# A change to a kernel

A Trainium2 kernel in raw Bass. Each change is traced through the code before it is run; then its result is given, and at the end why.

## The inputs

From the reference program:

~~~python
D_MODEL = 1024
BATCH = 1
SEQ = 512
DEPTH = 1
N_META = 16
GRID_W = 64
Q_BLOCK = 128
ROPE_THETA = 10000.0
MLA_HEADS = 4
Q_LORA = 256
KV_LORA = 128
NOPE_DIM = 128
ROPE_DIM = 64
V_DIM = 128
QK_DIM = NOPE_DIM + ROPE_DIM
GQA_HEADS = 4
GQA_KV_HEADS = 2
GQA_DIM = 128
AXIAL_HALF = GQA_DIM // 2
MLA_WIDTH = MLA_HEADS * V_DIM
GQA_WIDTH = GQA_HEADS * GQA_DIM
MIX_WIDTH = MLA_WIDTH + GQA_WIDTH
IN_SPLITS = (Q_LORA, KV_LORA, ROPE_DIM, GQA_HEADS * GQA_DIM, GQA_KV_HEADS * GQA_DIM, GQA_KV_HEADS * GQA_DIM)
IN_COLS = sum(IN_SPLITS)
IN_OFFSETS = tuple(int(o) for o in np.cumsum(IN_SPLITS)[:-1])
N_EXPERTS = 32
TOP_K = 4
D_FF = D_MODEL
SWIGLU_LIMIT = 7.0
SWIGLU_ALPHA = 1.702
RMS_EPS = 1e-6
LN_EPS = 1e-5
DEEPNORM_ALPHA = (2.0 * DEPTH) ** 0.25
DEEPNORM_BETA = (8.0 * DEPTH) ** -0.25
CHUNK = 64
N_PREV_CHUNKS = 8
BAND = (N_PREV_CHUNKS + 1) * CHUNK
HEAD_DIM = 64
H_A = 8
H_B = 4
V_DIM_B = 2 * HEAD_DIM
W_A = H_A * HEAD_DIM
QK_B = H_B * 2 * HEAD_DIM
REL_CLIP = 128
def setup_inputs(seed=0):
    out = dict(first_inputs(seed))
    for name, value in second_inputs(seed + 1).items():
        if name != "x":
            out[name + "_2"] = value
    return out
def setup_inputs(seed=0):
    import zlib
    import numpy as np
    out = dict(_drawn_inputs(seed))
    spreads = {}
    factors = {'b_router': 3.862,
     'b_gate_up': 8.0,
     'b_down': 5.836,
     'b_gate_2': 6.491,
     'rel_bias_2': 3.876,
     'lambda_q1_2': 8.0,
     'lambda_k1_2': 8.0,
     'lambda_q2_2': 64.0,
     'lambda_k2_2': 51.616,
     'subln_g_2': 5.459,
     'ln1_b_2': 2.712,
     'ln2_b_2': 2.797}
    for name, (base, spread) in spreads.items():
        noise = np.random.default_rng([zlib.crc32(name.encode()), seed]).standard_normal(out[name].shape)
        drawn = base * np.exp(spread * noise) if base else spread * noise
        out[name] = __import__('jax').numpy.asarray(drawn.astype(out[name].dtype))
    for name, factor in factors.items():
        out[name] = (out[name] * factor).astype(out[name].dtype)
    return out
~~~

## The kernel

This version passes the check below. Parts that the changes do not touch are left out, as marked.

~~~python
import math
from contextlib import ExitStack
import concourse.bass as bass
from concourse import mybir
F32 = mybir.dt.float32
I32 = mybir.dt.int32
U32 = mybir.dt.uint32
F32R = mybir.dt.float32r
ALU = mybir.AluOpType
ACT = mybir.ActivationFunctionType
AX = mybir.AxisListType
P = 128
D = 1024
KD = D // P
S = 512
NT = S // P
META = 16
# ... lines 18 to 25 left out
E, TOPK = 32, 4
T = 128
EMBED_ORDER = (4, 0, 1, 2, 3)
XTRA = (S * TOPK - E) // T
ITEMS = E + XTRA
LAST = E - 1
OVER = ITEMS + 1 - LAST
# ... lines 33 to 39 left out
SW = 4096
NW, NH = 3, 2
PIECES = 4
# ... lines 43 to 47 left out
DH = 64
# ... lines 49 to 53 left out
TWO_PI_PARTS = (6.28125, 0.0019350051879882812, 3.0199160695e-07)
CHAINS = {
# ... lines 56 to 62 stand in the diff
    "scores_psum": [("s_psum", 32), ("sa_psum", 32), ("sb_psum", 32)],
    "probs_psum": [("pT_psum", 32), ("pTa_psum", 32), ("pTb_psum", 16)],
# ... lines 65 to 73 left out
    "std_act": [("o_std", 2), ("ob_std", 1)],
    "ln_var": [("ln0_var", 5)] + [(f"ln{n}_var", 4) for n in range(1, 5)],
# ... lines 76 to 82 stand in the diff
    "inv_dve": [("inv", 32), ("inva", 16), ("b_inv", 16)],
# ... lines 84 to 92 stand in the diff
    "added": [("pos_in", 16)],
    "places_dve": [("placed", 4)],
# ... lines 95 to 108 left out
def build(nc, A, out):
    ctx = ExitStack()
    with ctx:
# ... lines 112 to 117 left out
        sem = Sems()
# ... lines 119 to 122 left out
        PS = ctx.enter_context(nc.psum_tensor("PS", [P, 8, 512], F32))
# ... lines 124 to 137 left out
        meta_i = sb("meta_i", [1, 32], I32)
        tl_i = sb("tl_i", [P, ITEMS + 1], I32)
        tl_c = sb("tl_c", [P, 1], I32)
        to_i = sb("to_i", [P, ITEMS + 1], I32)
        to_c = sb("to_c", [P, 1], I32)
        xs = sb("xs", [P, 720])
        ident, permG, permB, triu, ones = (cm[:, i, :] for i in range(5))
        EPS_LN, EPS_1, EPS_2, INV, SGN = (colc[:, i:i + 1] for i in range(5))
        TOKID1, PAD1, PMOD = colc[:, 6:10], colc[:, 10:11], colc[:, 11:12]
        def v(at, *shape, parts=P, of=act):
            n = 1
            for x in shape:
                n *= x
            a = of[0:parts, at:at + n]
            if len(shape) == 2:
                a = a.rearrange("p (a b) -> p a b", a=shape[0])
            if len(shape) == 3:
                a = a.rearrange("p (a b c) -> p a b c", a=shape[0], b=shape[1])
            return a
# ... lines 157 to 190 left out
        H1 = ring[:, 20480:24576].rearrange("p (t d) -> p t d", t=NT)
# ... lines 192 to 195 left out
        RT = 25600
# ... lines 197 to 202 left out
        gate = v(RT + 864, NT, TOPK)
        gsum = v(RT + 880, NT)
        grec = v(RT + 884, NT)
        rankp = v(RT + 888, NT * TOPK)
        slotf = v(RT + 904, NT * TOPK)
        itemf = v(RT + 920, NT * TOPK)
        cntc = v(RT + 936, 1, parts=E)
        xc = v(RT + 937, 1, parts=E)
        prec = v(RT + 938, 1, parts=E)
        xt2 = v(RT + 939, 3, parts=E)
        Fm = v(RT + 942, 32, parts=E)
        last_at = v(RT + 974, 1)
# ... lines 215 to 226 stand in the diff
        iotas = v(11776, P)
        GT = part(5120, NT, P, parts=3 * E)
        Gf3 = part(5744, NT, 3 * E)
        bd3 = part(3072, D, parts=3 * E)
        bd = v(4096, D, parts=3 * E)
# ... lines 232 to 234 left out
        yb = v(3072, D)
        aThi, aTlo = part(4096, 2, 4 * T), part(5120, 2, 4 * T)
        bias2 = part(6144, 2 * D)
        bgu = v(0, 2 * D, parts=2 * E)
        xThi, xTlo = part(8192, KD, T), part(9216, KD, T)
        xg = v(10240, D)
        selall = v(11264, ITEMS + 1)
        sel = part(11312, P)
        slot_gate = v(11440, ITEMS + 1)
# ... lines 244 to 307 left out
        def past(name, value):
            on, base = BASE.get(name, (name, 0))
            return sem[on], base + value
        def signal(name, by=1):
            given[name] = given.get(name, 0) + by
            return sem[BASE.get(name, (name, 0))[0]]
        def latest(name):
            return past(name, given[name])
        def put(name, b):
            on = signal(name)
            where[name, given[name]] = b
            return on
        def bank_of(name, n):
            return PS[:, where[name, n], :]
        @block.tensor
        def _(eng):
# ... lines 324 to 328 left out
            def mm(o, lhsT, rhs, first=True, last=True, **kw):
                return eng.matmul(o, lhsT, rhs, start=first, stop=last, **kw)
# ... lines 331 to 529 left out
            def project(g, t):
                eng.wait_ge(*past("oT_out", NT * g + t + 1))
                rows = slice(t * P, (t + 1) * P)
                for hf in range(2):
                    n, cols = 8 * g + 2 * t + hf, slice(hf * 512, (hf + 1) * 512)
# ... lines 535 to 556 left out
            def take(b, name, value):
                eng.wait_ge(*free[b])
                free[b] = past(name, value)
            def ranks(t):
                b = (5, 3, 4, 5)[t]
                take(b, "first_hot", 2 * t + 1)
                for s_ in range(t + 1):
                    if s_ == t:
                        eng.wait_ge(*past("tile_routed", 3 * t + 3))
                    ins = mm(PS[:, b, 0:E], triu if s_ == t else ones, Mm[:, s_, :], s_ == 0, s_ == t)
                ins.then_inc(put("rank_psum", b), 1)
            ranks(0)
            cur[0] = 0
            turn_tile(NT - 1)
# ... lines 571 to 595 stand in the diff
                eng.wait_ge(*past("token_hot", t + 1))
                for j in range(TOPK):
                    ins = mm(PS[:, 4, 0:2 * E], OHs[:, TOPK * t + j, :], listing[:, TOPK * t + j, :], t + j == 0,
                             t + j == NT + TOPK - 2)
            ins.then_inc(put("list_psum", 4), 1)
            def prefixes():
                eng.wait_ge(*past("extras", 1))
                take(5, "prefix_out", 2)
                mm(PS[:, 5, 0:E + 1], xc.to_broadcast([E, P]), triu[0:E, 0:E + 1])
                mm(PS[0:E, 5, 64:65], triu[0:E, 0:E], xc).then_inc(put("prefix_psum", 5), 1)
            def turn_gates():
                eng.wait_ge(*past("gates_split", 1))
                take(4, "gT_out", 1)
                for t in range(NT):
                    ins = eng.transpose(PS[0:3 * E, 4, t * P:(t + 1) * P], Gf3[:, t, :].bitcast(F32), ident)
                ins.then_inc(put("gT_psum", 4), 1)
            def extras_of():
                eng.wait_ge(*past("extra_of", 1))
# ... lines 614 to 631 stand in the diff
                                        gb[:, hh, :].rearrange("s (m j) -> s j m", j=4)[:, j, :], ident)
                ins.then_inc(sem[f"act_turned{hh}"], 1)
            eng.sem_inc(sem["down_used"], 4)
            def bf3(banks, lhs, c, kk, first, last, place=None, halves=range(2)):
                hi = W1hi[c % CS if place is None else place]
# ... lines 637 to 644 left out
            def base(n):
                t, hf = n // 2, n % 2
                if n == 0:
                    eng.wait_ge(*past("gT_out", 1))
# ... lines 649 to 651 left out
                mm(PS[:, b, :], GT[:, t, :], bd3[:, hf * 512:(hf + 1) * 512]).then_inc(put("base_psum", b), 1)
            def bias(hh, first):
                for n in range(2):
                    cols = slice((2 * hh + n) * 512, (2 * hh + n + 1) * 512)
                    ins = mm(PS[:, 2 * hh + n, :], sel, bias2[:, cols], first, not first)
                return ins
            def first_gate_up():
# ... lines 659 to 661 left out
                for c in range(8):
                    hh = c // 4
                    if c == 4:
                        eng.wait_ge(*past("bias_lo", 2))
# ... lines 666 to 670 left out
                    if c == 3:
                        eng.wait_ge(sem["sel_ready"], 1)
                        eng.wait_ge(*past("bias_lo", 1))
                        eng.wait_ge(*past("bias_padded", 1))
# ... lines 675 to 680 left out
                    if c >= 4:
                        base(2 * c - 8)
# ... lines 683 to 689 stand in the diff
                    eng.wait_ge(sem[f"lin_sat{hh}"], i)
                    eng.wait_ge(sem[f"glu_act{hh}"], i)
                    bias(hh, True)
                    for c in range(4 * hh, 4 * hh + 4):
                        eng.wait_ge(sem["low"], count_high(i, c))
                        for kk in range(2):
# ... lines 696 to 705 stand in the diff
                turn_rows()
            def turn_gated(i, hh):
# ... lines 708 to 710 left out
            def down(i):
                eng.wait_ge(sem["down_free"], i)
                for hh in range(2):
                    eng.wait_ge(sem[f"aT_low{hh}"], i)
                    for c in range(8 + 2 * hh, 10 + 2 * hh):
                        eng.wait_ge(sem["low"], count_high(i, c))
                        for kk in range(2):
                            j = 2 * (c % 2) + kk
                            ins = bf3(4, (aThi[:, hh, j * T:(j + 1) * T], aTlo[:, hh, j * T:(j + 1) * T]), c, kk,
                                      hh == 0 and j == 0, hh == 1 and j == 3)
                        ins.then_inc(sem["down_used"], 1)
                        if c == 10:
                            turn_gated(i, 0)
                turn_gated(i, 1)
            def last_gate_up(i, hh):
                eng.wait_ge(sem[f"lin_sat{hh}"], i)
                eng.wait_ge(sem[f"glu_act{hh}"], i)
                for n in range(2):
                    cols = slice((2 * hh + n) * 512, (2 * hh + n + 1) * 512)
                    mm(PS[:, 2 * hh + n, :], sel, bias2[:, cols], True, False)
                for c in range(4 * hh, 4 * hh + 4):
                    eng.wait_ge(sem["low"], count_last(i, "gate_up", c))
                    for kk in range(2):
                        k = 2 * (c % 4) + kk
                        ins = bf3(2 * hh, (xThi[:, k, :], xTlo[:, k, :]), c, kk, False, k == KD - 1,
                                  place_last("gate_up", c))
# ... lines 737 to 739 left out
                return bf3(4, (aThi[:, hh, j * T:(j + 1) * T], aTlo[:, hh, j * T:(j + 1) * T]), c, kk,
                           hh == 0 and j == 0, hh == 1 and j == 3, place_last(kind, c), **kw)
# ... lines 742 to 752 stand in the diff
            n_extra = eng.value_load(meta_i[0:1, 17:18], min_val=0, max_val=XTRA)
            with eng.Fori(0, XTRA) as o:
                with eng.If(o < n_extra):
                    gate_up(o + LAST)
                    down(o + LAST)
            final = n_extra + LAST
# ... lines 759 to 761 left out
            eng.wait_ge(sem["down_free"], final)
# ... lines 763 to 772 left out
            eng.wait_ge(sem["down_free"], final + 1)
# ... lines 774 to 873 left out
            def scores_a(q):
# ... lines 875 to 879 left out
                for e in range(2):
                    rows = slice(DH * e, DH * (e + 1))
# ... lines 882 to 1064 left out
        def _(eng):
# ... lines 1066 to 1142 left out
            n_extra = eng.value_load(meta_i[0:1, 17:18], min_val=0, max_val=XTRA)
# ... lines 1144 to 1203 left out
        def _(eng):
# ... lines 1205 to 1217 left out
            def centre(n):
                t = EMBED_ORDER[n]
                rows = P if t < NT else META
# ... lines 1221 to 1223 left out
            for n, t in enumerate(EMBED_ORDER):
                rows = P if t < NT else META
# ... lines 1226 to 1359 left out
            eng.wait_ge(*past("mix_psum", 16))
            def gate_exp(t):
                eng.wait_ge(*past("tile_routed", 3 * t + 2))
                A_(gate[:, t, :], v8[:, t, 0:TOPK], ACT.Exp, bias=grec[:, t:t + 1],
                          accum_out=gsum[:, t:t + 1]).then_inc(signal("gate_exp"), 1)
# ... lines 1365 to 1369 left out
            A_(small[:, 44:46], small[:, 42:44], ACT.Exp).then_inc(signal("lam_exp"), 1)
            eng.wait_ge(*past("logits_psum", NT))
            for t in range(NT):
                eng.wait_ge(*past("tile_routed", 3 * t + 3))
                A_(listing[:, TOPK * t:TOPK * (t + 1), 0:E], OH[:, TOPK * t:TOPK * (t + 1), :], ACT.Copy,
                   scale=TOKID1[:, t:t + 1]).then_inc(signal("token_hot"), 1)
            eng.wait_ge(*past("bias_one", 1))
            for hh in range(2):
# ... lines 1378 to 1389 stand in the diff
            def sigmoid(i, hh, again=True):
                eng.wait_ge(sem["gate_up_used"], 8 * i + (4 * hh + 4))
                if again:
                    eng.wait_ge(sem[f"glu_act{hh}"], i)
                gate_up = PS[:, 2 * hh:2 * hh + 2, :].rearrange("s b (m e) -> s b m e", e=2)
                A_(sg[:, hh, :].rearrange("s (b m) -> s b m", b=2), gate_up[:, :, :, 0], ACT.Sigmoid,
                   scale=1.702).then_inc(sem[f"sig_done{hh}"], 1)
            def act_high(i, hh):
                eng.wait_ge(sem[f"act_turned{hh}"], i)
                A_(aThi[:, hh, :], PS[:, 6 + hh, :], ACT.Copy).then_inc(sem[f"aT_high{hh}"], 1)
            def take_product(i):
                eng.wait_ge(sem["down_used"], 4 * i)
                eng.wait_ge(sem["added"], 16 * i - 16)
                A_(yb, PS[:, 4:6, :].rearrange("p a b -> p (a b)"), ACT.Copy,
                   scale=slot_gate[:, bass.ds(i - 2, 1)]).then_inc(sem["down_free"], 1)
            eng.sem_inc(sem["down_free"], 1)
            def item(i, second=False):
                if not second:
                    chunk_high(i, 0)
                chunk_high(i, 1)
                act_high(i, 0)
                chunk_high(i, 2)
                chunk_high(i, 3)
                act_high(i, 1)
                if not second:
                    take_product(i)
                for c in range(4, 8):
                    chunk_high(i, c)
                sigmoid(i, 0)
                for c in range(8, CH):
                    chunk_high(i, c)
                sigmoid(i, 1)
                rows_high(i + 1)
            eng.wait_ge(*past("prefix_psum", 1))
            A_(prefix, bank_of("prefix_psum", 1)[:, 0:E + 1], ACT.Copy).then_inc(signal("prefix_out"), 1)
            A_(prec, bank_of("prefix_psum", 1)[0:E, 64:65], ACT.Copy).then_inc(signal("prefix_out"), 1)
            chunk_high(0, 6, first=True)
            eng.wait_ge(*past("router_in", 80))
            eng.wait_ge(*past("list_psum", 1))
            A_(bd3, bd, ACT.Copy).then_inc(signal("bd_high"), 1)
            eng.wait_ge(*past("gated", 1))
# ... lines 1431 to 1440 stand in the diff
            item(1, second=True)
            with eng.Fori(2, LAST) as i:
                item(i)
            eng.wait_ge(sem["meta_ready"], 1)
            n_extra = eng.value_load(meta_i[0:1, 17:18], min_val=0, max_val=XTRA)
            with eng.Fori(0, XTRA) as o:
                with eng.If(o < n_extra):
                    item(o + LAST)
# ... lines 1449 to 1484 left out
            def split_piece(n, m):
                cols = slice(m * SW // PIECES, (m + 1) * SW // PIECES)
# ... lines 1487 to 1502 left out
            for m in range(PIECES):
                cols = slice(m * SW // PIECES, (m + 1) * SW // PIECES)
# ... lines 1505 to 1645 left out
            for t in range(NT):
                ln_std(4, t + 1, t)
                for hf in range(2):
                    cols = slice(hf * 512, (hf + 1) * 512)
# ... lines 1650 to 1653 left out
        def _(eng):
            ts, tt, stt = eng.tensor_scalar, eng.tensor_tensor, eng.scalar_tensor_tensor
# ... lines 1656 to 1690 left out
            def centring(n):
                t = EMBED_ORDER[n]
                rows = P if t < NT else META
# ... lines 1694 to 1729 left out
            def square(j):
                xs, _, need = job(j)
# ... lines 1732 to 1734 left out
                for m, x in enumerate(xs):
                    w = x.shape[1]
                    tok = tt(sqb[:, j % 2, m * S:m * S + w], x, x, ALU.mult)
                    if m == len(xs) - 1:
                        tok.then_inc(signal("squared"), 1)
            def scale(j):
                xs, gs, _ = job(j)
# ... lines 1742 to 1807 left out
            def take_heads(g, t):
                n, rows = NT * g + t + 1, slice(t * P, (t + 1) * P)
# ... lines 1810 to 1898 left out
            def first_hot(t):
                eng.wait_ge(*past("rank_psum", t + 1))
                eng.tensor_copy(R2[:, t, :], bank_of("rank_psum", t + 1)[:, 0:E]).then_inc(
                    signal("first_hot"), 1)
# ... lines 1903 to 1920 left out
            eng.tensor_reduce(rankp, picked, AX.X, ALU.add).then_inc(signal("dve_step"), 1)
# ... lines 1922 to 1931 left out
            def base(n):
# ... lines 1933 to 1935 left out
                stt(x, x, ALPHA, bank_of("base_psum", n + 1), ALU.mult, ALU.add).then_inc(signal("based"), 1)
            def swiglu(i, hh, again=True):
                eng.wait_ge(sem[f"sig_done{hh}"], i + 1)
                gate_up = PS[:, 2 * hh:2 * hh + 2, :].rearrange("s b (m e) -> s b m e", e=2)
# ... lines 1940 to 1947 left out
                stt(gb[:, hh, :], gb[:, hh, :], GLU_TOP, lb[:, hh, :], ALU.min, ALU.mult).then_inc(
                    sem[f"a_ready{hh}"], 1)
            def act_low(i, hh):
                eng.wait_ge(sem[f"aT_high{hh}"], i)
                tt(aTlo[:, hh, :], PS[:, 6 + hh, :], aThi[:, hh, :].bitcast(F32), ALU.subtract).then_inc(
                    sem[f"aT_low{hh}"], 1)
            def list_items():
                listed = bank_of("list_psum", 1)
                ts(pad, listed[:, 0:LAST], 0.0, PAD1, ALU.is_equal, ALU.mult).then_inc(signal("dve_step"), 1)
                eng.wait_ge(*latest("dve_step"))
# ... lines 1958 to 1964 stand in the diff
                ts(meta_i[0:1, 1:18], of[0:1, 0:17], float(LAST), None, ALU.min).then_inc(signal("over_named"), 1)
                ts(selall[:, LAST:ITEMS], of[:, 0:XTRA + 1], float(LAST), PMOD, ALU.min, ALU.is_equal).then_inc(
# ... lines 1967 to 1989 stand in the diff
                chunk_low(i, 2)
                chunk_low(i, 3)
                act_low(i, 1)
                for c in range(4, 8):
                    chunk_low(i, c)
# ... lines 1995 to 2002 stand in the diff
                chunk_low(0, c)
            swiglu(0, 0, again=False)
# ... lines 2005 to 2010 left out
            eng.wait_ge(*past("lam_exp", 1))
            tt(lamn, small[:, 45:46], small[:, 44:45], ALU.subtract).then_inc(signal("dve_step"), 1)
# ... lines 2013 to 2016 left out
            base(6)
# ... lines 2018 to 2025 stand in the diff
            with eng.Fori(0, XTRA) as o:
                with eng.If(o < n_extra):
                    item(o + LAST)
            final = n_extra + LAST
            def last_low(kind, c):
                eng.wait_ge(sem["high"], count_last(final, kind, c))
                tt(W1lo[c], W1[c], W1hi[place_last(kind, c)].bitcast(F32), ALU.subtract).then_inc(sem["low"], 1)
# ... lines 2033 to 2048 left out
            eng.tensor_copy(place_of, tl_c[:, :]).then_inc(signal("dve_step"), 1)
# ... lines 2050 to 2057 left out
            def split_piece(n, m):
                cols = slice(m * SW // PIECES, (m + 1) * SW // PIECES)
# ... lines 2060 to 2069 left out
            def low_product(n):
                eng.wait_ge(*past("y_hi", n + 1))
                cols = slice(n * 512, (n + 1) * 512)
# ... lines 2073 to 2104 left out
                eng.tensor_reduce(small[:, 32:34], e, AX.X, ALU.max).then_inc(signal("dve_step"), 1)
# ... lines 2106 to 2171 left out
            def heads_low(g, tiles=range(NT)):
                for t in tiles:
                    rows = o2_rows(t, g)
# ... lines 2175 to 2251 left out
        def _(eng):
# ... lines 2253 to 2303 left out
            eng.tensor_copy(maskb, hank.bitcast(I32)).then_inc(signal("pool_step"), 1)
# ... lines 2305 to 2318 left out
            eng.iota(iotas, [[1, P]], base=0, channel_multiplier=0, allow_small_or_imprecise_dtypes=True).then_inc(
                signal("iotas_in"), 1)
            eng.wait_ge(*latest("iotas_in"))
            eng.wait_ge(*past("sines", 2))
# ... lines 2323 to 2328 left out
            ts(selall[:, 0:LAST], iotas[:, 0:LAST], PMOD, None, ALU.is_equal).then_inc(signal("sel_made"), 1)
            eng.wait_ge(*latest("sel_made"))
            eng.tensor_copy(sel, selall[:, 0:1].to_broadcast([P, P])).then_inc(sem["sel_ready"], 1)
            eng.wait_ge(*past("bias_in", 32))
            up = bgu.rearrange("e (m t) -> e m t", t=2)[:, :, 1]
            ts(up, up, 1.0, None, ALU.add).then_inc(signal("bias_one"), 1)
            eng.wait_ge(*latest("bias_one"))
# ... lines 2336 to 2348 stand in the diff
            eng.wait_ge(*latest("pool_step"))
            tt(xc, xt2[:, 0:1], xt2[:, 1:2], ALU.add).then_inc(signal("pool_step"), 1)
            eng.wait_ge(*latest("pool_step"))
            tt(xc, xc, xt2[:, 2:3], ALU.add).then_inc(signal("extras"), 1)
            for t in range(NT):
                eng.wait_ge(*past(f"h1_{t}_out", 16))
            eng.wait_ge(*past("tokens_listed", 1))
            def gather(n):
                eng.sem_inc(sem["pool_passed"], 1)
                eng.tensor_copy(tl_c[:, :], tl_i[:, bass.ds(n, 1)]).then_inc(sem["rows_named"], 1)
                eng.wait_ge(sem["rows_named"], n)
                eng.sem_inc(sem["pool_passed"], 1)
# ... lines 2361 to 2366 stand in the diff
                    sem["sel_ready"], 1)
# ... lines 2368 to 2372 left out
            def count_past():
                eng.wait_ge(*past("prefix_out", 2))
                eng.tensor_copy(Fm[:, 16:17], xc).then_inc(signal("pool_step"), 1)
                tt(prec, prec, xc, ALU.add).then_inc(signal("pool_step"), 1)
                eng.wait_ge(*latest("pool_step"))
                ts(Fm[:, 0:16], iotas[0:E, 0:16], prec, None, ALU.is_ge).then_inc(signal("extra_of"), 1)
                ts(first_item, prefix[:, 0:E], float(LAST), None, ALU.add).then_inc(signal("pool_step"), 1)
                ts(last_at, prefix[:, E:E + 1], float(LAST), None, ALU.add).then_inc(signal("pool_step"), 1)
                eng.wait_ge(*latest("pool_step"))
                ts(first_item[:, LAST:E], first_item[:, LAST:E], last_at, -1.0, ALU.subtract, ALU.add).then_inc(
                    signal("pool_step"), 1)
                ts(beyond, R2, float(T), None, ALU.is_ge).then_inc(signal("pool_step"), 1)
                ts(more_past, R2, float(2 * T), None, ALU.is_ge).then_inc(signal("pool_step"), 1)
                eng.wait_ge(*latest("pool_step"))
                tt(tiles_past, beyond, more_past, ALU.add).then_inc(signal("pool_step"), 1)
# ... lines 2388 to 2390 left out
                tt(tiles_past, tiles_past, more_past, ALU.add).then_inc(signal("pool_step"), 1)
                tt(beyond, beyond, across(first_item), ALU.mult).then_inc(signal("pool_step"), 1)
                eng.wait_ge(*latest("pool_step"))
                tt(beyond, beyond, tiles_past, ALU.add).then_inc(signal("pool_step"), 1)
                ts(more_past, tiles_past, -float(T), None, ALU.mult).then_inc(signal("pool_step"), 1)
                eng.wait_ge(*latest("pool_step"))
                tt(more_past, more_past, R2, ALU.add).then_inc(signal("pool_step"), 1)
                ts(beyond[:, :, 0:LAST], beyond[:, :, 0:LAST], -1.0, None, ALU.add).then_inc(signal("pool_step"), 1)
                ts(beyond[:, :, LAST:E], beyond[:, :, LAST:E], last_at, None, ALU.add).then_inc(signal("pool_step"), 1)
                eng.wait_ge(*latest("pool_step"))
            def pick(x, to):
                for t in range(NT):
                    chosen = slice(TOPK * t, TOPK * (t + 1))
                    tt(picked[:, chosen, :], OH[:, chosen, :], x[:, t:t + 1, :].to_broadcast([P, TOPK, E]),
                       ALU.mult).then_inc(signal("pool_step"), 1)
                eng.wait_ge(*latest("pool_step"))
                n = E // 2
                while n > 1:
                    tt(picked[:, :, 0:n], picked[:, :, 0:n], picked[:, :, n:2 * n], ALU.add).then_inc(
                        signal("pool_step"), 1)
                    eng.wait_ge(*latest("pool_step"))
                    n //= 2
                tt(to.rearrange("p (k o) -> p k o", o=1), picked[:, :, 0:1], picked[:, :, 1:2], ALU.add).then_inc(
# ... lines 2414 to 2442 stand in the diff
                eng.tensor_copy(to_c[:, :], to_i[:, bass.ds(i - 2, 1)]).then_inc(sem["places_named"], 1)
                eng.wait_ge(sem["places_named"], i - 1)
# ... lines 2445 to 2453 stand in the diff
            def item(i):
                next_rows(i)
# ... lines 2456 to 2474 stand in the diff
            with eng.Fori(0, XTRA) as o:
                with eng.If(o < n_extra):
                    item(o + LAST)
            final = n_extra + LAST
            add_product(final)
            eng.wait_ge(sem["rows_in"], 16 * final)
            eng.sem_inc(sem["pool_passed"], 1)
            eng.tensor_copy(tl_c[:, :], to_i[:, bass.ds(final, 1)]).then_inc(sem["last_named"], 1)
            add_product(final + 1)
# ... lines 2484 to 2524 left out
def constants():
# ... lines 2526 to 2538 left out
    cols = np.zeros((P, 16), f)
# ... lines 2540 to 2542 left out
    cols[rot, 3] = inv[d[rot] % 8]
    cols[rot, 4] = np.where(d[rot] < 8, -1.0, 1.0)
# ... lines 2545 to 2583 left out
~~~

## The check

Each version is built for the chip and then run in the instruction-level simulator with its race detector on. The run must end, and the outputs must be finite and agree with the reference within bounds. A version can fail by a data race, a semaphore race, a deadlock, NaN or inf, wrong values, a read of memory that it has not written, or a refusal by the build. The simulator fills memory that was never written with NaN and refuses most reads of bytes that still belong to an earlier tile.

## Change 1, to the kernel above

~~~diff
--- before.py
+++ after.py
@@ -56,7 +56,7 @@
     "turned_psum": [("hT_psum", 9), ("oT_psum", 8), ("h1T_psum", 8), ("x2T_psum", 8), ("o2T_psum", 8),
                     ("x3T_psum", 8)],
     "product_psum": [("z_psum", 14), ("vg_psum", 5), ("qr_psum", 4), ("qn_psum", 4), ("kn_psum", 8), ("v_psum", 5),
-                     ("mix_psum", 16), ("rank_psum", 4), ("count_psum", 1), ("list_psum", 1),
+                     ("mix_psum", 16), ("rank_psum", 4), ("rows_psum", 2), ("count_psum", 1), ("list_psum", 1),
                      ("prefix_psum", 1), ("gT_psum", 1), ("base_psum", 8), ("extra_psum", 1), ("over_psum", 4), ("va2_psum", 4), ("qa2_psum", 4),
                      ("ka2_psum", 4), ("qb2_psum", 4), ("kb2_psum", 4), ("vb2_psum", 4),
                      ("mix2_psum", 8), ("ff2_psum", 16)],
@@ -76,7 +76,7 @@
     "ln_std": [("ln0_std", 5)] + [(f"ln{n}_std", 4) for n in range(1, 5)],
     "ln_out": [("ln0_out", 4)] + [(f"ln{n}_out", 4) for n in (1, 2, 3)] + [("ln4_out", 8)],
     "ln_gb": [(f"ln{n}_gb", 32) for n in range(5)],
-    "misc_act": [("sines", 2), ("gate_exp", 4), ("lam_exp", 1), ("count_out", 1), ("prefix_out", 2), ("gT_out", 1)],
+    "misc_act": [("sines", 2), ("gate_exp", 4), ("lam_exp", 1), ("rows_out", 2), ("count_out", 1), ("prefix_out", 2), ("gT_out", 1)],
     "partner_dve": [("rope_sin", 14), ("rope2_sin", 8)],
     "max_dve": [("max", 32), ("maxa", 16), ("maxb", 16)],
     "probs_dve": [("pT_out", 64), ("pTa_out", 16), ("pTb_out", 16)],
@@ -84,9 +84,9 @@
     "turned_gains": [("oT_out", 8), ("o2T_lo", 8)],
     "residual_dve": [("mix", 16), ("y_lo", 2), ("summed", 8), ("mix2", 8), ("ff_out", 16)],
     "routing_dve": [("lam_dot", 2), ("tile_routed", 3 * 4), ("based", 8)],
-    "lists_dve": [("first_hot", 8), ("list_hot", 8), ("tokens_listed", 1), ("places_listed", 1), ("gates_listed", 1),
-                  ("over_named", 3), ("over_listed", 3)],
-    "routing_pool": [("sel_made", 1), ("bias_one", 1), ("bias_padded", 1), ("bias_lo", 2), ("extras", 1), ("gated", 1),
+    "lists_dve": [("first_hot", 8), ("list_hot", 8), ("bias_lo", 2), ("gated", 1), ("tokens_listed", 1), ("places_listed", 1),
+                  ("gates_listed", 1), ("over_named", 3), ("over_halved", 1), ("over_summed", 1), ("over_listed", 3)],
+    "routing_pool": [("sel_made", 1), ("bias_one", 1), ("bias_padded", 1), ("extras", 1),
                      ("gates_split", 1), ("bd_low", 1), ("extra_of", 1), ("over_made", 4)],
     "lists_act": [("token_hot", 4), ("bias_hi", 2), ("bd_high", 1), ("gates_high", 2)],
     "biased_dve": [("sa_biased", 16), ("sb_masked", 16)],
@@ -215,12 +215,13 @@
         prefix = v(RT + 976, E + 1)
         R2 = v(11936, NT, E)
         Gf = v(12064, NT, E)
-        over_tok = v(11936, TOPK, 2 * OVER)
+        over_tok = [v(11936 + m * TOPK * 2 * OVER, TOPK, 2 * OVER) for m in range(2)]
         beyond, tiles_past, more_past = xs[:, 512:640].rearrange("p (t e) -> p t e", t=NT), v(RT + 512, NT, E), v(RT + 640, NT, E)
         picked = xs[:, 0:512].rearrange("p (k e) -> p k e", e=E)
         first_item = xs[:, 640:640 + E]
         pad, pad_over = xs[:, 672:672 + LAST], xs[:, 672 + LAST:672 + LAST + OVER]
-        over_hot = xs[:, 0:512].rearrange("p (k s) -> p k s", k=TOPK)
+        over_hot = [x.rearrange("p (k s) -> p k s", k=TOPK) for x in (xs[:, 0:512], v(RT, TOPK * P))]
+        over_half, over_sum = xs[:, 512:512 + 2 * OVER], xs[:, 512 + 2 * OVER:512 + 4 * OVER]
         OH0 = v(R0, NT, P)
         OHs = v(2048, NT * TOPK, P)
         listing = v(5120, NT * TOPK, 2 * E)
@@ -571,25 +572,30 @@
             ranks(1)
             router(NT - 1)
             ranks(2)
-            def first_rows(t):
-                eng.wait_ge(*past("first_hot", 2 * t + 2))
-                rows = H1[:, t, :].rearrange("s (p k) -> s k p", k=KD)
+            def first_rows(hf):
+                take(hf, "rows_out", hf + 1)
+                for t in range(NT):
+                    if hf == 0:
+                        eng.wait_ge(*past("first_hot", 2 * t + 2))
+                    ins = mm(PS[:, hf, :], OH0[:, t, :], H1[:, t, hf * 512:(hf + 1) * 512], t == 0, t == NT - 1)
+                    if hf == 0 and t == 0:
+                        ranks(3)
+                ins.then_inc(put("rows_psum", hf), 1)
+            def turn_rows():
                 for k in range(KD):
-                    b = 6 + k // 4
-                    if t == 0 and k % 4 == 0:
-                        eng.wait_ge(*free[b])
-                    ins = mm(PS[:, b, k % 4 * P:(k % 4 + 1) * P], rows[:, k, :], OH0[:, t, :], t == 0 and k % 4 == 0,
-                             t == NT - 1 and k % 4 == 3, skip_group_check=True)
-                return ins
+                    ins = eng.transpose(PS[:, 6 + k // 4, k % 4 * P:(k % 4 + 1) * P],
+                                        xg.rearrange("s (p k) -> s k p", k=KD)[:, k, :], ident)
+                ins.then_inc(sem["rows_turned"], 1)
             first_rows(0)
             first_rows(1)
-            ranks(3)
-            first_rows(2)
-            first_rows(3).then_inc(sem["rows_turned"], 1)
             take(3, "count_out", 1)
             for t in range(NT):
                 ins = mm(PS[0:E, 3, 0:1], Mm[:, t, :], ones[:, 0:1], t == 0, t == NT - 1)
             ins.then_inc(put("count_psum", 3), 1)
+            for b in (6, 7):
+                eng.wait_ge(*free[b])
+            eng.wait_ge(*past("rows_out", 2))
+            turn_rows()
             take(4, "gates_listed", 1)
             for t in range(NT):
                 eng.wait_ge(*past("list_hot", 2 * t + 2))
@@ -614,18 +620,11 @@
                 take(5, "over_named", 3)
                 mm(PS[:, 5, 0:XTRA + 2], ones[0:E, :], Fm[:, 0:XTRA + 2]).then_inc(put("extra_psum", 5), 1)
             def list_over(t):
-                if t == 0:
-                    take(4, "over_listed", 3)
                 eng.wait_ge(*past("over_made", t + 1))
                 for j in range(TOPK):
-                    ins = mm(PS[:, 4, 0:2 * OVER], over_hot[:, j, :], over_tok[:, j, :], t + j == 0,
-                             t + j == NT + TOPK - 2)
+                    ins = mm(PS[:, 4, 0:2 * OVER], over_hot[t % 2][:, j, :], over_tok[t % 2][:, j, :],
+                             t % 2 + j == 0, t % 2 + j == TOPK)
                 ins.then_inc(put("over_psum", 4), 1)
-            def turn_rows():
-                for k in range(KD):
-                    ins = eng.transpose(PS[:, 6 + k // 4, k % 4 * P:(k % 4 + 1) * P],
-                                        xg.rearrange("s (p k) -> s k p", k=KD)[:, k, :], ident)
-                ins.then_inc(sem["rows_turned"], 1)
             def turn_act(hh):
                 for j in range(4):
                     ins = eng.transpose(PS[:, 6 + hh, j * P:(j + 1) * P],
@@ -683,7 +682,7 @@
                         base(2 * c - 7)
                 eng.wait_ge(sem["rows_in"], 16)
                 turn_rows()
-            def gate_up(i, over=False):
+            def gate_up(i):
                 eng.wait_ge(sem["xT_low"], i + 1)
                 eng.wait_ge(sem["sel_ready"], i + 1)
                 for hh in range(2):
@@ -696,10 +695,12 @@
                             k = 2 * (c % 4) + kk
                             ins = bf3(2 * hh, (xThi[:, k, :], xTlo[:, k, :]), c, kk, False, k == KD - 1)
                         ins.then_inc(sem["gate_up_used"], 1)
-                        if over and c == 0:
+                        if isinstance(i, int) and i == 1 and c == 0:
                             extras_of()
-                        if over and c % 2 == 0:
-                            list_over(c // 2)
+                        if isinstance(i, int) and i > 1 and c == 6:
+                            eng.wait_ge(sem["down_free"], i)
+                            list_over(2 * i - 4)
+                            list_over(2 * i - 3)
                 eng.wait_ge(sem["rows_in"], 16 * i + 16)
                 eng.wait_ge(sem["aT_low0"], i)
                 eng.wait_ge(sem["aT_low1"], i)
@@ -742,11 +743,17 @@
             first_gate_up()
             turn_gated(0, 0)
             turn_gated(0, 1)
-            gate_up(1, over=True)
+            gate_up(1)
             for b in (4, 5):
                 eng.wait_ge(*free[b])
             down(1)
-            with eng.Fori(2, LAST) as i:
+            gate_up(2)
+            eng.wait_ge(*past("over_halved", 1))
+            down(2)
+            gate_up(3)
+            eng.wait_ge(*past("over_summed", 1))
+            down(3)
+            with eng.Fori(4, LAST) as i:
                 gate_up(i)
                 down(i)
             eng.wait_ge(sem["meta_ready"], 1)
@@ -1378,12 +1385,16 @@
                 cols = slice(hh * D, (hh + 1) * D)
                 A_(bias2[0:2 * E, cols], bgu[:, cols], ACT.Copy).then_inc(signal("bias_hi"), 1)
             chunk_high(0, 3, first=True)
-            eng.wait_ge(*past("count_psum", 1))
-            A_(cntc, bank_of("count_psum", 1)[0:E, 0:1], ACT.Copy).then_inc(signal("count_out"), 1)
+            for hf in range(2):
+                eng.wait_ge(*past("rows_psum", hf + 1))
+                A_(xg[:, hf * 512:(hf + 1) * 512], bank_of("rows_psum", hf + 1), ACT.Copy).then_inc(
+                    signal("rows_out"), 1)
             def rows_high(n):
                 eng.wait_ge(sem["rows_turned"], n + 1)
                 A_(xThi.rearrange("p k s -> p (k s)"), PS[:, 6:8, :].rearrange("p a b -> p (a b)"),
                    ACT.Copy).then_inc(sem["xT_high"], 1)
+            eng.wait_ge(*past("count_psum", 1))
+            A_(cntc, bank_of("count_psum", 1)[0:E, 0:1], ACT.Copy).then_inc(signal("count_out"), 1)
             rows_high(0)
             for c in range(4, CS):
                 chunk_high(0, c, first=True)
@@ -1431,10 +1442,10 @@
             for m in (0, 2):
                 A_(Gf3[:, :, m * E:(m + 1) * E], Gf, ACT.Copy).then_inc(signal("gates_high"), 1)
             chunk_high(0, 7, first=True)
+            sigmoid(0, 0, again=False)
             eng.wait_ge(*past("gT_psum", 1))
             A_(GT.rearrange("p a b -> p (a b)"), bank_of("gT_psum", 1)[0:3 * E, :], ACT.Copy).then_inc(
                 signal("gT_out"), 1)
-            sigmoid(0, 0, again=False)
             chunk_high(1, 0)
             sigmoid(0, 1, again=False)
             rows_high(1)
@@ -1958,7 +1969,7 @@
                 stt(to_i[:, 0:LAST], listed[:, 0:LAST], -1.0, pad, ALU.add, ALU.add).then_inc(
                     signal("places_listed"), 1)
                 eng.tensor_copy(slot_gate[:, 0:LAST], listed[:, E:E + LAST]).then_inc(signal("gates_listed"), 1)
-            def list_over():
+            def name_over():
                 eng.wait_ge(*past("extra_psum", 1))
                 of = bank_of("extra_psum", 1)
                 eng.tensor_copy(meta_i[0:1, 0:1], iotas[0:1, LAST - 1:LAST]).then_inc(signal("over_named"), 1)
@@ -1967,23 +1978,39 @@
                     signal("over_named"), 1)
                 eng.wait_ge(*latest("over_named"))
                 eng.sem_inc(sem["meta_ready"], 1)
+            def halve_over():
+                eng.wait_ge(*past("over_psum", 2))
+                eng.tensor_copy(over_half, bank_of("over_psum", 2)[:, 0:2 * OVER]).then_inc(signal("over_halved"), 1)
+            def list_over():
+                cols = slice(LAST, ITEMS + 1)
                 eng.wait_ge(*past("over_psum", NT))
-                listed, cols = bank_of("over_psum", NT), slice(LAST, ITEMS + 1)
-                ts(tl_i[:, cols], listed[:, 0:OVER], -1.0, 0.0, ALU.add, ALU.max).then_inc(signal("over_listed"), 1)
-                ts(pad_over, listed[:, 0:OVER], 0.0, PAD1, ALU.is_equal, ALU.mult).then_inc(signal("dve_step"), 1)
+                tt(over_sum, bank_of("over_psum", NT)[:, 0:2 * OVER], over_half, ALU.add).then_inc(
+                    signal("over_summed"), 1)
+                eng.wait_ge(*latest("over_summed"))
+                ts(tl_i[:, cols], over_sum[:, 0:OVER], -1.0, 0.0, ALU.add, ALU.max).then_inc(signal("over_listed"), 1)
+                ts(pad_over, over_sum[:, 0:OVER], 0.0, PAD1, ALU.is_equal, ALU.mult).then_inc(signal("dve_step"), 1)
                 eng.wait_ge(*latest("dve_step"))
-                stt(to_i[:, cols], listed[:, 0:OVER], -1.0, pad_over, ALU.add, ALU.add).then_inc(
+                stt(to_i[:, cols], over_sum[:, 0:OVER], -1.0, pad_over, ALU.add, ALU.add).then_inc(
                     signal("over_listed"), 1)
-                eng.tensor_copy(slot_gate[:, cols], listed[:, OVER:2 * OVER]).then_inc(signal("over_listed"), 1)
+                eng.tensor_copy(slot_gate[:, cols], over_sum[:, OVER:2 * OVER]).then_inc(signal("over_listed"), 1)
+            for hh in range(2):
+                cols = slice(hh * D, (hh + 1) * D)
+                eng.wait_ge(*past("bias_hi", hh + 1))
+                eng.wait_ge(*past("bias_one", 1))
+                tt(bias2[0:E, cols], bgu[0:E, cols], bias2[0:E, cols].bitcast(F32), ALU.subtract).then_inc(
+                    signal("bias_lo"), 1)
             rows_low(0)
+            eng.wait_ge(*past("list_hot", 2 * NT))
+            eng.tensor_reduce(Gf, listing.rearrange("p (t k) c -> p t k c", k=TOPK)[:, :, :, E:2 * E].rearrange(
+                "p t k e -> p t e k"), AX.X, ALU.add).then_inc(signal("gated"), 1)
             eng.wait_ge(*past("list_psum", 1))
             ts(tl_i[:, 0:LAST], bank_of("list_psum", 1)[:, 0:LAST], -1.0, 0.0, ALU.add, ALU.max).then_inc(
                 signal("tokens_listed"), 1)
             for c in range(1, 4):
                 chunk_low(0, c)
             list_items()
-            def item(i, second=False):
-                if not second:
+            def item(i, then=None):
+                if then is not name_over:
                     chunk_low(i, 0)
                 chunk_low(i, 1)
                 act_low(i, 0)
@@ -1995,8 +2022,8 @@
                 swiglu(i, 0)
                 for c in range(8, CH):
                     chunk_low(i, c)
-                if second:
-                    list_over()
+                if then:
+                    then()
                 swiglu(i, 1)
                 rows_low(i + 1)
             for c in range(4, 6):
@@ -2018,8 +2045,10 @@
             base(7)
             swiglu(0, 1, again=False)
             rows_low(1)
-            item(1, second=True)
-            with eng.Fori(2, LAST) as i:
+            item(1, name_over)
+            item(2, halve_over)
+            item(3, list_over)
+            with eng.Fori(4, LAST) as i:
                 item(i)
             eng.wait_ge(sem["meta_ready"], 1)
             n_extra = eng.value_load(meta_i[0:1, 17:18], min_val=0, max_val=XTRA)
@@ -2336,13 +2365,6 @@
             eng.wait_ge(*past("logits_psum", NT))
             eng.wait_ge(*past("first_hot", 2 * NT))
             eng.memset(bias2[2 * E:P, :].bitcast(F32), 0.0).then_inc(signal("bias_padded"), 1)
-            for hh in range(2):
-                cols = slice(hh * D, (hh + 1) * D)
-                eng.wait_ge(*past("bias_hi", hh + 1))
-                if hh == 0:
-                    eng.wait_ge(*latest("bias_padded"))
-                tt(bias2[0:E, cols], bgu[0:E, cols], bias2[0:E, cols].bitcast(F32), ALU.subtract).then_inc(
-                    signal("bias_lo"), 1)
             eng.wait_ge(*past("count_out", 1))
             for m in range(3):
                 ts(xt2[:, m:m + 1], cntc, float(T * (m + 1)), None, ALU.is_gt).then_inc(signal("pool_step"), 1)
@@ -2361,6 +2383,9 @@
                 eng.indirect_dma_start(out=xg, out_offset=None, in_=h1_d,
                                        in_offset=bass.IndirectOffsetOnAxis(ap=tl_c[:, 0:1], axis=0)
                                        ).then_inc(sem["rows_in"], 16)
+            def next_rows(i):
+                eng.wait_ge(sem["rows_turned"], i + 1)
+                gather(i + 1)
             def select(n):
                 eng.sem_inc(sem["pool_passed"], 1)
                 eng.tensor_copy(sel, selall[:, bass.ds(n, 1)].to_broadcast([P, P])).then_inc(
@@ -2414,29 +2439,24 @@
                     signal("pool_step"), 1)
                 eng.wait_ge(*latest("pool_step"))
             def over_table(t):
-                if t:
-                    eng.wait_ge(*past("over_psum", t))
+                if t > 1:
+                    eng.wait_ge(*past("over_psum", t - 1))
+                hot, tok = over_hot[t % 2], over_tok[t % 2]
                 for k in range(TOPK):
                     n = TOPK * t + k
-                    ts(over_hot[:, k, :], iotas, slotf[:, n:n + 1], None, ALU.is_equal).then_inc(signal("pool_step"), 1)
-                    ts(over_tok[:, k, 0:OVER], iotas[:, LAST:ITEMS + 1], itemf[:, n:n + 1], TOKID1[:, t:t + 1],
+                    ts(hot[:, k, :], iotas, slotf[:, n:n + 1], None, ALU.is_equal).then_inc(signal("pool_step"), 1)
+                    ts(tok[:, k, 0:OVER], iotas[:, LAST:ITEMS + 1], itemf[:, n:n + 1], TOKID1[:, t:t + 1],
                        ALU.is_equal, ALU.mult).then_inc(signal("pool_step"), 1)
-                    ins = ts(over_tok[:, k, OVER:], iotas[:, LAST:ITEMS + 1], itemf[:, n:n + 1], gate[:, t, k:k + 1],
+                    ins = ts(tok[:, k, OVER:], iotas[:, LAST:ITEMS + 1], itemf[:, n:n + 1], gate[:, t, k:k + 1],
                              ALU.is_equal, ALU.mult)
                     ins.then_inc(*((signal("pool_step"), 1) if k < TOPK - 1 else (signal("over_made"), 1)))
-            gather(1)
-            by_pick = listing.rearrange("p (t k) c -> p t k c", k=TOPK)[:, :, :, E:2 * E]
-            eng.wait_ge(*past("list_hot", 2 * NT))
-            tt(Gf, by_pick[:, :, 0, :], by_pick[:, :, 1, :], ALU.add).then_inc(signal("pool_step"), 1)
-            for k in (2, 3):
-                eng.wait_ge(*latest("pool_step"))
-                tt(Gf, Gf, by_pick[:, :, k, :], ALU.add).then_inc(signal("pool_step" if k == 2 else "gated"), 1)
+            next_rows(0)
+            eng.wait_ge(*past("gated", 1))
             eng.wait_ge(*past("gates_high", 2))
             tt(Gf3[:, :, E:2 * E], Gf, Gf3[:, :, 0:E].bitcast(F32), ALU.subtract).then_inc(signal("gates_split"), 1)
             eng.wait_ge(*past("bd_high", 1))
             tt(bd3[0:E, :], bd[0:E, :], bd3[0:E, :].bitcast(F32), ALU.subtract).then_inc(signal("bd_low"), 1)
             count_past()
-            pick(beyond, itemf)
             def add_product(i):
                 eng.wait_ge(sem["down_free"], i)
                 eng.sem_inc(sem["pool_passed"], 1)
@@ -2445,9 +2465,6 @@
                 eng.sem_inc(sem["pool_passed"], 1)
                 eng.indirect_dma_start(out=acc_d, out_offset=bass.IndirectOffsetOnAxis(ap=to_c[:, 0:1], axis=0),
                                        in_=yb, in_offset=None, compute_op=ALU.add).then_inc(sem["added"], 16)
-            def next_rows(i):
-                eng.wait_ge(sem["rows_turned"], i + 1)
-                gather(i + 1)
             def next_select(i):
                 eng.wait_ge(sem["gate_up_used"], 8 * i + 5)
                 select(i + 1)
@@ -2456,19 +2473,38 @@
                 add_product(i)
                 next_select(i)
             next_select(0)
-            pick(more_past, slotf)
-            over_table(0)
+            next_rows(1)
             for t in range(NT):
                 eng.wait_ge(*past("based", 2 * t + 2))
                 eng.dma_start(acc_d[t * P:(t + 1) * P, :], H1[:, t, :]).then_inc(signal("sums_begun", 16), 16)
             eng.dma_start(acc_d[S:S + T, :], H1[:, 0, :]).then_inc(signal("sums_begun", 16), 16)
-            next_rows(1)
-            for t in range(1, NT):
-                over_table(t)
+            pick(beyond, itemf)
             next_select(1)
+            pick(more_past, slotf)
+            over_table(0)
             eng.wait_ge(*past("places_listed", 1))
+            eng.wait_ge(*past("sums_begun", 80))
+            next_rows(2)
+            add_product(2)
+            over_table(1)
+            next_select(2)
+            over_table(2)
+            next_rows(3)
+            add_product(3)
+            over_table(3)
+            next_select(3)
             eng.wait_ge(*past("over_listed", 3))
-            eng.wait_ge(*past("sums_begun", 80))
+            next_rows(4)
+            add_product(4)
+            next_select(4)
+            with eng.Fori(5, LAST) as i:
+                item(i)
+            n_extra = eng.value_load(meta_i[0:1, 17:18], min_val=0, max_val=XTRA)
+            with eng.Fori(0, XTRA) as o:
+                with eng.If(o < n_extra):
+                    item(o + LAST)
+            final = n_extra + LAST
+            add_product(final)
             with eng.Fori(2, LAST) as i:
                 item(i)
             n_extra = eng.value_load(meta_i[0:1, 17:18], min_val=0, max_val=XTRA)
~~~

### Trace

1. The diff, in order.
- CHAINS: adds `rows_psum` 2, `rows_out` 2, `over_halved` and `over_summed`; moves `bias_lo` and `gated` from `routing_pool` to `lists_dve`.
- Views: `over_tok` and `over_hot` become pairs; `over_half` and `over_sum` are new in `xs`.
- PE start: `first_rows` writes banks 0 and 1, then `turn_rows` transposes `xg` into banks 6 and 7.
- PE items: `list_over` moves into items 2 and 3, on bank 4; the loop starts at 4.
- ACT: copies rows into `xg`; `count_out` and `sigmoid(0, 0)` move.
- DVE: takes `bias_lo` and `gated`; splits the over lists into `name_over`, `halve_over` and `list_over`.
- Pool: drops `bias_lo` and `Gf`, unrolls items 0 to 4, and has loops at the end.

2. Sizes. XTRA = (2048 - 32) // 128 = 15, ITEMS = 47, LAST = 31, OVER = 17. `over_half` is xs[512:546] and `over_sum` is xs[546:580]. Both lie over `beyond` (xs[512:640]). Can DVE write there while Pool still reads it? `halve_over` waits for `over_psum` 2, which needs `over_made` 2. Pool signals that after `pick(beyond, itemf)`, whose trailing waits finish the reads. Closed.

3. `over_tok[0]` is 11936 to 12072 and `over_tok[1]` is 12072 to 12208, over R2 and Gf. Pool's `count_past` ends its R2 reads before the tables, and Gf is read by ACT before `gates_high` and by Pool before `gates_split`. `over_hot[1]` is RT to RT+512, below `tiles_past` at RT+512. Other users of that range are in lines left out.

4. Row path at the start. `first_rows(0)` runs `ranks(3)` after its first matmul, so `rank_psum` 4 precedes `rows_psum` 1, as the chain lists. The two accumulation groups are in banks 0 and 5, so neither start flag clears the other's bits. ACT copies each half to `xg`, PE waits for `rows_out` 2, and Pool's `next_rows(0)` waits for `rows_turned` 1 before gather(1) overwrites `xg`. On ACT, `lam_exp`, `rows_out`, `count_out` and `prefix_out` follow the chain order.

5. DVE's `bias_lo` waits for `bias_hi` and `bias_one`. It writes partitions 0 to 31, while the Pool memset writes from partition 64, so dropping the `bias_padded` wait there costs nothing. PE still waits for both. `gated` comes before `tokens_listed`, as in `lists_dve`.

6. Can items 2 and 3 lock up? In gate_up(2) at c == 6, PE waits for `down_free` 2 and `over_made` 1 and 2. Pool reaches `over_table(1)` after `next_rows(2)` (`rows_turned` 3, from the end of gate_up(1)) and `add_product(2)` (`down_free` 2, from ACT after down(1)). Neither needs PE past c == 6. `next_select(2)` comes after the table and needs `gate_up_used` 21, which gate_up(2) gives. `halve_over` needs only `over_psum` 2, after which PE passes `over_halved` into down(2). Item 3 repeats this with `over_table(3)` after `add_product(3)`, whose `down_free` 3 follows down(2). No cycle is visible.

7. Bank 4. `list_over(0)` starts at t % 2 + j == 0 and stops at `list_over(1)`, j = 3. `down(2)` reuses bank 4 only after `over_halved`, and the second pair waits for `down_free` 3. `tt(over_sum, PSUM, over_half)` has one PSUM input, which the engine allows.

8. Pool's tail. Added lines run `with eng.Fori(5, LAST)`, the extras loop, `final = n_extra + LAST` and `add_product(final)`. The next context line is still `with eng.Fori(2, LAST) as i:` with `item(i)`. It is followed by the old `n_extra` load and, in the kernel, by the old extras loop, `add_product(final)`, `eng.wait_ge(sem["rows_in"], 16 * final)` and so on. Is the old loop removed somewhere? No minus line removes it. Pool therefore executes items 2 to 30 a second time.

9. Second pass, i = 2, with n_extra = 0 as an example, so final = 31. `next_rows(2)` waits for `rows_turned` 3, long met. gather(3) issues `tensor_copy(tl_c, ...)` incrementing `rows_named`, then `eng.wait_ge(sem["rows_named"], n)` with n = 3. Gathers 1 to 31 have already brought `rows_named` to 31, so this wait does not hold for the new copy. The indirect DMA takes its offsets from `tl_c` while the copy may still be writing it. The Trainium skill says that Pool completion gates only what waits on the instruction's semaphore. Read and write are unordered.

10. Could the earlier reads of `tl_c` and `xg` also collide? `add_product(31)` waits for `down_free` 31, which ACT gives after down(30). PE issues that after gate_up(30) waited for `rows_in` 496 and turned the rows. So those reads are over; the new copy against its own DMA remains the race.

11. Then `add_product(2)` runs. `down_free` 2 is met, so it copies into `to_c` at once. The DMA of `add_product(31)` reads `to_c` and nothing has waited for its `added` count; step 9's wait is on `rows_named`. This is a second unordered pair. `places_named` >= 1 is also stale, so the following DMA may read `to_c` mid-copy.

12. `yb`: ACT's next product waits for `added` against a count that the DMA of `add_product(31)` completes. It may then write `yb` while the duplicate accumulating DMA reads it. That DMA also raises `added` alongside the one in flight. The Trainium skill warns that two DMAs in flight on one semaphore can fill each other's count, so a semaphore race is also present, but later in Pool's stream.

13. Would the second pass hang? `rows_turned`, `down_free` and `gate_up_used` are all past its thresholds, so it runs through. If nothing stopped it, stale products would be added again to `acc_d` and the outputs would be wrong.

14. Forecast. The new over-list and row paths close on the printed waits. The leftover second item loop fails on every schedule: its waits are already satisfied, so `tl_c`, then `to_c` and `yb`, are accessed with nothing ordering the two sides. The first of these is met at the duplicate gather, ahead of the mixed `added` counts and of the wrong sums. A data race is expected first.

Verdict before the run: it fails with a data race (chance of passing: 3 in 100).

### Result

The version failed with a data race.

~~~text
RaceCondition: Single-core race (core 0)
READ(tl_c) without proper synchronization with prior op WRITE(tl_c) which is Pool instruction #323, but this READ is only synchronized with Pool instructions through #321.
Prior Instruction I-11923 :  PL TensorCopy out=[dt.int32@tl_c_set:[[1, 128], [1, 1]]] in=[dt.int32@tl_i_set:R[Pool_tmp_11926][[48, 128], [1, 1]]]  update:S[rows_named]++1
Current Instruction I-11932 :  PL DMACopy out=[dt.float32@act_set+10240:[[26624, 128], [1, 1024]]] in=[dt.float32@h1_d_set:[[1024, 512], [1, 1024]], dt.int32@tl_c_set:[[1, 128], [1, 1]], R[Pool_last_index_11930]] queue=qPoolDynamic mode=Copy oob_is_err=True cce_op=AluOpType.bypass single_packet=False ant_dge_precooked=False  update:S[rows_in]+=16
~~~

## Trying a fix

Steps 8 and 9 found this. I-11923 is the `tl_c` copy behind `rows_named`; I-11932 is the gather raising `rows_in`. Pool copy #323 is unawaited because the stale threshold proves only #321. Pool needs one pass, so the second loops and extra `add_product(final)` go.

~~~diff
--- before.py
+++ after.py
@@ -2506,12 +2506,4 @@
             final = n_extra + LAST
             add_product(final)
-            with eng.Fori(2, LAST) as i:
-                item(i)
-            n_extra = eng.value_load(meta_i[0:1, 17:18], min_val=0, max_val=XTRA)
-            with eng.Fori(0, XTRA) as o:
-                with eng.If(o < n_extra):
-                    item(o + LAST)
-            final = n_extra + LAST
-            add_product(final)
             eng.wait_ge(sem["rows_in"], 16 * final)
             eng.sem_inc(sem["pool_passed"], 1)
~~~

Items 2 to 4 stay unrolled and the loop covers 5 to 30, so `rows_named` and `places_named` meet each threshold exactly when its copy finishes. Then `add_product(final)` runs once and the tail follows. The printed waits for the split over lists close. The remaining risk is a hidden overlap of `over_hot[1]` or `over_tok[1]` with a view in lines left out, which weighs little against passing. Chance of passing: 88 in 100.

The patched version passed the check.

The run confirms that one pass of Pool's items passes the check; it was not run on a chip. The patch cures the fault, gives up no part of the change and adds no wait. The cause has "the stale threshold proves only #321", but the message ties #321 to no semaphore, and a threshold of 3 vouches only for the copies of the first three gathers.

## Why change 1 failed

The rule that decides the case follows from the code: a wait for at least a count orders a copy only if the count cannot be reached without that copy's own increment, or without one that is ordered after the copy has finished. Before the change Pool went through its items once and each n was gathered once, rising, so every threshold needed the newest copy. A chip would be harmed: in the second pass whatever `yb` then holds would be added again to the rows of earlier items (not run).

The trace in hindsight. The forecast was right. Steps 8 and 9 decided it, and recounting 31, 496 and 21 agrees.

Step 14 closes the new paths on the printed waits only, and step 3 left other users of the RT range to left-out lines. The patched version, which keeps those paths, settles that doubt for the simulator, as it does the deadlock question of step 6.

Steps 10 and 12 rest partly on ACT's final products, which are left out. The second faults of steps 11 and 12, on `to_c`, `yb` and `added`, were never reached by a run; the patched version has no second pass to cause them.

To carry over. When a change unrolls the first trips of a loop, read the context lines after the added code for the old loop, and check that no absolute semaphore threshold can be reached without the increment it is meant to await.
